# Rework of the weight look-ahead, the choice of projection form and the scheduling of the FFN convolution epilogue

A Trainium2 kernel in Tile, reviewed for correctness before it was run.

## The reference

~~~python
import math
import jax
import jax.numpy as jnp
from jax import lax
import numpy as np
D_MODEL = 2048
BATCH = 1
SEQ = 256
DEPTH = 2
N_MIXERS = 2
N_A_LAYERS = (DEPTH + 1) // 2
N_B_LAYERS = DEPTH // 2
EPS = 1e-6
NEG = -1e30
A_HEAD_DIM = 128
A_HEADS_PER_GROUP = 4
A_PATTERNS = ((128, 1), (512, 4), (2048, 16))
A_N_GROUPS = len(A_PATTERNS)
A_HEADS = A_HEADS_PER_GROUP * A_N_GROUPS
A_QKV_W = A_HEADS * A_HEAD_DIM
A_OUT_W = A_HEADS_PER_GROUP * A_HEAD_DIM
QBLK = 128
CHUNK = 128
B_GROUPS = 12
B_GROUP_W = 128
B_W = B_GROUPS * B_GROUP_W
MEM_LEN = 256
MEM_HEADS = 4
MEM_HEAD_DIM = 128
MEM_W = MEM_HEADS * MEM_HEAD_DIM
A_IN = 3 * A_QKV_W + MEM_W
A_OUT_IN = A_OUT_W + MEM_W
B_IN = 2 * B_W + MEM_W
B_OUT_IN = B_W + MEM_W
FF = 5632
CONV_W = 3
kernel_name = "hybrid_dilated_sgu_memory_encoder"
def rmsnorm(x, g):
    xf = x.astype(jnp.float32)
    y = xf * lax.rsqrt(jnp.mean(xf * xf, axis=-1, keepdims=True) + EPS)
    return (y * g.astype(jnp.float32)).astype(x.dtype)
def alibi_slopes():
    return (2.0 ** (-8.0 * (np.arange(A_HEADS) + 1) / A_HEADS)).astype(np.float32)
def dilated_window_attention(q, k, v, dilation, n_side, slopes):
    B, S, H, E = q.shape
    L = S // dilation
    nblk = -(-L // QBLK)
    Lp = nblk * QBLK
    W = QBLK + 2 * n_side
    qs = q.reshape(B, L, dilation, H, E)
    ks = k.reshape(B, L, dilation, H, E)
    vs = v.reshape(B, L, dilation, H, E)
    qb = jnp.pad(qs, ((0, 0), (0, Lp - L), (0, 0), (0, 0), (0, 0)))
    qb = qb.reshape(B, nblk, QBLK, dilation, H, E)
    pad_k = ((0, 0), (n_side, n_side + Lp - L), (0, 0), (0, 0), (0, 0))
    kp = jnp.pad(ks, pad_k)
    vp = jnp.pad(vs, pad_k)
    idx = np.arange(nblk)[:, None] * QBLK + np.arange(W)[None, :]
    kb = kp[:, idx]
    vb = vp[:, idx]
    s = jnp.einsum('bnqrhe,bnkrhe->bnrhqk', qb.astype(jnp.float32),
                   kb.astype(jnp.float32)) * (E ** -0.5)
    rel = np.arange(W)[None, :] - n_side - np.arange(QBLK)[:, None]
    band = np.abs(rel) <= n_side
    jk = np.arange(nblk)[:, None] * QBLK - n_side + np.arange(W)[None, :]
    valid = (jk >= 0) & (jk < L)
    mask = band[None, :, :] & valid[:, None, :]
    dist = (np.abs(rel) * dilation).astype(np.float32)
    alibi = -slopes[:, None, None] * dist[None]
    s = s + alibi[None, None, None]
    s = jnp.where(mask[None, :, None, None], s, NEG)
    lse = jax.nn.logsumexp(s, axis=-1)
    p = jnp.exp(s - lse[..., None])
    o = jnp.einsum('bnrhqk,bnkrhe->bnqrhe', p, vb.astype(jnp.float32))
    o = o.reshape(B, Lp, dilation, H, E)[:, :L].reshape(B, S, H, E)
    lse = lse.transpose(0, 1, 4, 2, 3).reshape(B, Lp, dilation, H)[:, :L].reshape(B, S, H)
    return o, lse
def mixer_a(proj):
    B, S, _ = proj.shape
    qkv = proj.reshape(B, S, 3, A_N_GROUPS, A_HEADS_PER_GROUP, A_HEAD_DIM)
    slopes_all = jnp.asarray(alibi_slopes())
    outs, lses = [], []
    for g, (window, dilation) in enumerate(A_PATTERNS):
        n_side = (window // 2) // dilation
        sl = slopes_all[g * A_HEADS_PER_GROUP:(g + 1) * A_HEADS_PER_GROUP]
        o, l = dilated_window_attention(qkv[:, :, 0, g], qkv[:, :, 1, g],
                                        qkv[:, :, 2, g], dilation, n_side, sl)
        outs.append(o)
        lses.append(l)
    outs = jnp.stack(outs)
    wts = jax.nn.softmax(jnp.stack(lses), axis=0)
    comb = jnp.sum(wts[..., None] * outs, axis=0)
    return comb.reshape(B, S, A_OUT_W).astype(proj.dtype)
def mixer_b(proj_uv, v_norm_g, w_s, s_bias):
    B, S, _ = proj_uv.shape
    uv = jax.nn.gelu(proj_uv, approximate=False)
    u, v = uv[..., :B_W], uv[..., B_W:]
    v = rmsnorm(v, v_norm_g)
    vc = v.reshape(B, S // CHUNK, CHUNK, B_GROUPS, B_GROUP_W)
    mixed = jnp.einsum('gpq,bcqge->bcpge', w_s, vc) + s_bias.T[None, None, :, :, None]
    return u * mixed.reshape(B, S, B_W)
def memory_cross_attention(qm, mem_n, w_kv):
    B, S, _ = qm.shape
    M = mem_n.shape[1]
    kv = jnp.einsum('bmd,df->bmf', mem_n, w_kv).reshape(B, M, 2, MEM_HEADS, MEM_HEAD_DIM)
    q = qm.reshape(B, S, MEM_HEADS, MEM_HEAD_DIM).astype(jnp.float32)
    k = kv[:, :, 0].astype(jnp.float32)
    v = kv[:, :, 1].astype(jnp.float32)
    s = jnp.einsum('bshe,bmhe->bhsm', q, k) * (MEM_HEAD_DIM ** -0.5)
    p = jax.nn.softmax(s, axis=-1)
    o = jnp.einsum('bhsm,bmhe->bshe', p, v)
    return o.reshape(B, S, MEM_W).astype(qm.dtype)
def conv_ffn(h, w_up, conv_w, conv_b, w_down):
    a = jnp.einsum('bsd,df->bsf', h, w_up)
    ap = jnp.pad(a, ((0, 0), (1, 1), (0, 0)))
    a = ap[:, :-2] * conv_w[0] + ap[:, 1:-1] * conv_w[1] + ap[:, 2:] * conv_w[2] + conv_b
    gate, val = a[..., :FF], a[..., FF:]
    return jnp.einsum('bsf,fd->bsd', jax.nn.gelu(gate, approximate=False) * val, w_down)
def setup_inputs(seed: int = 0) -> dict:
    key = jax.random.key(seed)
    ks = jax.random.split(key, 20)
    def nrm(k, shape, scale):
        return jax.random.normal(k, shape, jnp.float32) * scale
    D = D_MODEL
    return {
        "x": nrm(ks[0], (BATCH, SEQ, D), 1.0),
        "mem": nrm(ks[1], (BATCH, MEM_LEN, D), 1.0),
        "mix_norm_g": 1.0 + nrm(ks[2], (DEPTH, D), 0.02),
        "ffn_norm_g": 1.0 + nrm(ks[3], (DEPTH, D), 0.02),
        "mem_norm_g": 1.0 + nrm(ks[4], (DEPTH, D), 0.02),
        "w_mem_kv": nrm(ks[5], (DEPTH, D, 2 * MEM_W), D ** -0.5),
        "a_w_in": nrm(ks[6], (N_A_LAYERS, D, A_IN), D ** -0.5),
        "a_w_out": nrm(ks[7], (N_A_LAYERS, A_OUT_IN, D), A_OUT_IN ** -0.5),
        "b_w_in": nrm(ks[8], (N_B_LAYERS, D, B_IN), D ** -0.5),
        "b_v_norm_g": 1.0 + nrm(ks[9], (N_B_LAYERS, B_W), 0.02),
        "b_w_s": nrm(ks[10], (N_B_LAYERS, B_GROUPS, CHUNK, CHUNK), CHUNK ** -0.5),
        "b_s_bias": 1.0 + nrm(ks[11], (N_B_LAYERS, B_GROUPS, CHUNK), 0.02),
        "b_w_out": nrm(ks[12], (N_B_LAYERS, B_OUT_IN, D), B_OUT_IN ** -0.5),
        "ffn_w_up": nrm(ks[13], (DEPTH, D, 2 * FF), D ** -0.5),
        "ffn_conv_w": nrm(ks[14], (DEPTH, CONV_W, 2 * FF), CONV_W ** -0.5),
        "ffn_conv_b": nrm(ks[15], (DEPTH, 2 * FF), 0.02),
        "ffn_w_down": nrm(ks[16], (DEPTH, FF, D), FF ** -0.5),
        "final_norm_g": 1.0 + nrm(ks[17], (D,), 0.02),
    }
def reference(x, mem, mix_norm_g, ffn_norm_g, mem_norm_g, w_mem_kv, a_w_in, a_w_out,
              b_w_in, b_v_norm_g, b_w_s, b_s_bias, b_w_out, ffn_w_up, ffn_conv_w,
              ffn_conv_b, ffn_w_down, final_norm_g):
    for i in range(DEPTH):
        h = rmsnorm(x, mix_norm_g[i])
        mem_n = rmsnorm(mem, mem_norm_g[i])
        j = i // N_MIXERS
        if i % N_MIXERS == 0:
            proj = jnp.einsum('bsd,df->bsf', h, a_w_in[j])
            tok = mixer_a(proj[..., :3 * A_QKV_W])
            mem_out = memory_cross_attention(proj[..., 3 * A_QKV_W:], mem_n, w_mem_kv[i])
            w_out = a_w_out[j]
        else:
            proj = jnp.einsum('bsd,df->bsf', h, b_w_in[j])
            tok = mixer_b(proj[..., :2 * B_W], b_v_norm_g[j], b_w_s[j], b_s_bias[j])
            mem_out = memory_cross_attention(proj[..., 2 * B_W:], mem_n, w_mem_kv[i])
            w_out = b_w_out[j]
        cat = jnp.concatenate([tok, mem_out], axis=-1)
        x = x + jnp.einsum('bsf,fd->bsd', cat, w_out)
        h = rmsnorm(x, ffn_norm_g[i])
        x = x + conv_ffn(h, ffn_w_up[i], ffn_conv_w[i], ffn_conv_b[i], ffn_w_down[i])
    return rmsnorm(x, final_norm_g)
_drawn_inputs = setup_inputs
def setup_inputs(seed=0):
    import zlib
    import numpy as np
    out = dict(_drawn_inputs(seed))
    spreads = {}
    factors = {'mix_norm_g': 3.373,
     'mem_norm_g': 8.0,
     'b_v_norm_g': 27.246,
     'b_s_bias': 29.713,
     'final_norm_g': 7.958,
     'ffn_norm_g': 8.0,
     'ffn_conv_b': 8.0}
    for name, (base, spread) in spreads.items():
        noise = np.random.default_rng([zlib.crc32(name.encode()), seed]).standard_normal(out[name].shape)
        drawn = base * np.exp(spread * noise) if base else spread * noise
        out[name] = jnp.asarray(drawn.astype(out[name].dtype))
    for name, factor in factors.items():
        out[name] = (out[name] * factor).astype(out[name].dtype)
    return out
~~~

## The kernel before

This version passed the check below.

~~~python
from contextlib import ExitStack
from functools import partial
import concourse.bass as bass
import concourse.tile as tile
from concourse import mybir
from concourse._compat import with_exitstack
from concourse.masks import make_identity
F16 = mybir.dt.float16
F32 = mybir.dt.float32
I32 = mybir.dt.int32
AF = mybir.ActivationFunctionType
ALU = mybir.AluOpType
AX = mybir.AxisListType
P = 128
T = 256
D = 2048
KD = D // P
FF = 5632
FT = FF // P
KC = 4
KB = 8
FG = 512
PW = 2 * P
EPS = 1e-6
NEG = -1e30
NH = 4
NG = 3
BG = 12
E_SCALE = 128 ** -0.5
SLOPES = [2.0 ** (-8.0 * (i + 1) / 12) for i in range(12)]
DILATION = (1, 4, 16)
SIDE = (64, 64, 64)
SW = 64.0
S_CAT = (1.0, 0.25)
S_ACT = 0.125
S_QKV = 16.0
S_P = 16384.0
PIECES, FINE = 1, 4
CX = 4096.0
UP_FORM = (False, True)
IN_FORM = (False, True)
DOWN_K = 32
WARM = (36, 32, 36, 24)
AHEAD = 1
C_MEM, C_MIX, C_FFN, C_FIN, C_BV, C_CW, C_CB = 0, 32, 64, 96, 112, 124, 124 + 528
C_ALL = C_CB + 176
@with_exitstack
def trunk(ctx: ExitStack, tc: tile.TileContext, xT, memT, par, w, wsT, sbias, out):
    nc = tc.nc
    V, S, PE = nc.vector, nc.scalar, nc.tensor
    pool = ctx.enter_context(tc.tile_pool(name="pool", bufs=1))
    wraw = ctx.enter_context(tc.tile_pool(name="wraw", bufs=3))
    wsp = ctx.enter_context(tc.tile_pool(name="wsp", bufs=3))
    wsum = ctx.enter_context(tc.tile_pool(name="wsum", bufs=2))
    tmp = ctx.enter_context(tc.tile_pool(name="tmp", bufs=2))
    acc = ctx.enter_context(tc.tile_pool(name="acc", bufs=3, space=bass.MemoryType.PSUM))
    accb = ctx.enter_context(tc.tile_pool(name="accb", bufs=2, space=bass.MemoryType.PSUM))
    misc = ctx.enter_context(tc.tile_pool(name="misc", bufs=3, space=bass.MemoryType.PSUM))
    x = pool.tile([P, KD, T], F32, name="x")
    xs = pool.tile([P, KD, 2 * T], F16, name="xs")
    xu = pool.tile([P, KD, 2 * T], F16, name="xu")
    prm = pool.tile([P, C_ALL], F32, name="prm")
    ident = pool.tile([P, P], F32, name="ident")
    ident16 = pool.tile([P, P], F16, name="ident16")
    ones = pool.tile([P, P], F32, name="ones")
    busy = pool.tile([P, P], F16, name="busy")
    rm = pool.tile([P, 2], F32, name="rm")
    rmb = pool.tile([P, T], F32, name="rmb")
    km = pool.tile([P, NH, 2 * T], F16, name="km")
    own = {}
    pending = []
    fine = [0]
    def step():
        if pending:
            pending.pop(0)()
    rings = {"raw": [wraw] * 3, "whi": [wsp] * 3}
    more, turns = {}, {"raw": 0, "whi": 0}
    def next_of(name, dtype, ffn=False):
        r = more.get(name, rings[name]) if ffn else rings[name]
        turns[name] = (turns[name] + 1) % len(r)
        return r[turns[name]].tile([P, KC * FG], dtype, name=name)
    plan, ready = [], {}
    def block(*key):
        if key in ready:
            parts = ready.pop(key)
        else:
            assert not plan or plan.pop(0) == key
            parts = (block_t if len(key) == 5 else block_n)(*key)
        while plan and len(ready) < AHEAD:
            k = plan.pop(0)
            ready[k] = (block_t if len(k) == 5 else block_n)(*k)
        step()
        return parts
    def blocks_of(nk, kb):
        return [(k0, min(kb, nk - k0)) for k0 in range(0, nk, kb)]
    def planned(name, pairs, nk, form=lambda g: 0, kb=KB):
        plan.extend((name, g, k0, kc, k0 < form(g)) for g in pairs for k0, kc in blocks_of(nk, kb))
    def planned_n(name, groups):
        plan.extend((name, g, c) for g in groups for c in range(KD // KC))
    def block_n(name, g, c, loads=1, beside=None):
        pieces = FINE if fine[0] > 0 else PIECES
        fine[0] -= 1
        raw = next_of("raw", F32)
        hi = next_of("whi", F16)
        lo = wsp.tile([P, KC * FG], F16, name="wlo")
        src = w[name][g, c].rearrange("p k f -> p (k f)")
        for n in range(loads):
            if beside is not None:
                beside(n)
            f = slice(n * KC * FG // loads, (n + 1) * KC * FG // loads)
            nc.sync.dma_start(out=raw[:, f], in_=src[:, f])
        for n in range(pieces):
            f = slice(n * KC * FG // pieces, (n + 1) * KC * FG // pieces)
            S.activation(hi[:, f], raw[:, f], AF.Copy, scale=SW)
            V.scalar_tensor_tensor(lo[:, f], raw[:, f], SW, hi[:, f], op0=ALU.mult, op1=ALU.subtract)
        return hi.rearrange("p (k f) -> p k f", k=KC), lo.rearrange("p (k f) -> p k f", k=KC)
    def block_t(name, g, k0, kc, form):
        ffn = name[:2] in ("up", "do")
        pieces = max(1, FINE * kc // KB) if fine[0] > 0 else PIECES
        fine[0] -= 1
        raw = next_of("raw", F32, ffn)
        hi = next_of("whi", F16, ffn)
        lo = wsp.tile([P, KC * FG], F16, name="wlo")
        n = 2 * kc * P
        src = w[name][g, k0 * P * PW:(k0 + kc) * P * PW].rearrange("(p x) -> p x", p=P)
        rows = [z[:, :n].rearrange("p (j f) -> p j f", j=2) for z in (raw, hi, lo)]
        nc.sync.dma_start(out=raw[:, :n], in_=src)
        tiles = [z[:, :n].rearrange("p (j k f) -> p j k f", j=2, k=kc) for z in (hi, lo)]
        if not form:
            for i in range(pieces):
                f = slice(i * kc * P // pieces, (i + 1) * kc * P // pieces)
                r, h, l = (z[:, :, f] for z in rows)
                S.activation(h, r, AF.Copy, scale=SW)
                V.scalar_tensor_tensor(l, r, SW, h, op0=ALU.mult, op1=ALU.subtract)
            return tiles
        r, h, l = rows
        s2 = wsum.tile([P, KB * P], F16, name="ws2")
        s41 = wsum.tile([P, KC * FG], F16, name="ws41")
        S.activation(hi[:, :n], raw[:, :n], AF.Copy, scale=SW)
        S.activation(raw[:, :n], raw[:, :n], AF.Copy, scale=SW * CX)
        V.scalar_tensor_tensor(l[:, 0, :], h[:, 0, :], -CX, r[:, 0, :], op0=ALU.mult, op1=ALU.add)
        V.scalar_tensor_tensor(l[:, 1, :], h[:, 1, :], -1.0 - CX, r[:, 1, :], op0=ALU.mult, op1=ALU.add)
        V.tensor_tensor(s2[:, :n // 2], l[:, 1, :], l[:, 0, :], op=ALU.subtract)
        V.tensor_tensor(s41[:, :n].rearrange("p (j f) -> p j f", j=2), h,
                        s2[:, :n // 2].unsqueeze(1).to_broadcast([P, 2, n // 2]), op=ALU.add)
        return tiles + [s2[:, :n // 2].rearrange("p (k f) -> p k f", k=kc),
                        s41[:, :n].rearrange("p (j k f) -> p j k f", j=2, k=kc)]
    def project_t(name, g, act, nk, evac, sums=None, form=0, before=None, kb=KB):
        a = acc.tile([P, FG], F32, name="acc")
        b = accb.tile([P, FG], F32, name="accb") if form else None
        done = [0, 0]
        blocks = blocks_of(nk, kb)
        last = [blocks[-1][0] + blocks[-1][1], min(form, nk)]
        def mm(bank, at, n, weights, moving, stop=False):
            PE.matmul((a, b)[bank][:, at:at + n], weights, moving, start=done[bank] == 0, stop=stop)
            done[bank] = 1
        for c, (k0, kc) in enumerate(blocks):
            if before is not None:
                before(c)
            parts = block(name, g, k0, kc, k0 < form)
            hi, lo = parts[:2]
            end = k0 + kc == nk
            if k0 < form:
                s2, s41 = parts[2:]
                for k in range(kc):
                    mm(0, 0, T, hi[:, 0, k, :], act(k0 + k)[:, :T])
                    mm(0, 0, P, hi[:, 0, k, :], act(k0 + k)[:, T:T + P])
                step()
                for k in range(kc):
                    mm(0, T, T, hi[:, 1, k, :], act(k0 + k)[:, :T])
                    mm(0, T, P, hi[:, 1, k, :], sums(k0 + k)[:, 3 * P:])
                stop = k0 + kc == last[1]
                for k in range(kc):
                    mm(1, 0, P, lo[:, 0, k, :], act(k0 + k)[:, :P])
                for k in range(kc):
                    mm(1, P, P, lo[:, 1, k, :], sums(k0 + k)[:, 2 * P:3 * P])
                for k in range(kc):
                    mm(1, 3 * P, P, s2[:, k, :], sums(k0 + k)[:, P:2 * P])
                for k in range(kc):
                    mm(1, 2 * P, P, s41[:, 1, k, :], sums(k0 + k)[:, :P], stop=stop and k == kc - 1)
                for k in range(kc):
                    mm(0, P, P, s41[:, 0, k, :], act(k0 + k)[:, T + P:], stop=end and k == kc - 1)
                continue
            for j in range(2):
                if j == 1:
                    step()
                for k in range(kc):
                    mm(0, j * T, T, hi[:, j, k, :], act(k0 + k)[:, :T])
                    mm(0, j * T, T, hi[:, j, k, :], act(k0 + k)[:, T:])
                for k in range(kc):
                    mm(0, j * T, T, lo[:, j, k, :], act(k0 + k)[:, :T], stop=end and j == 1 and k == kc - 1)
        if not form:
            evac(g, a.rearrange("p (j t) -> p j t", j=2))
            return
        r = tmp.tile([P, FG], F32, name="wr", bufs=1)
        v = tmp.tile([P, P], F32, name="wv", bufs=1)
        S.activation(r[:, :P], b[:, :P], AF.Copy)
        V.tensor_tensor(v, b[:, 3 * P:], r[:, :P], op=ALU.add)
        V.tensor_tensor(r[:, P:3 * P].rearrange("p (a t) -> p a t", a=2), b[:, P:3 * P].rearrange("p (a t) -> p a t", a=2),
                        v.unsqueeze(1).to_broadcast([P, 2, P]), op=ALU.add)
        V.tensor_tensor(r[:, 3 * P:], b[:, 2 * P:3 * P], r[:, P:2 * P], op=ALU.add)
        V.scalar_tensor_tensor(r, r, 1.0 / CX, a, op0=ALU.mult, op1=ALU.add)
        evac(g, r.rearrange("p (j t) -> p j t", j=2))
    def form_sums(d, a):
        a1, a2, l1, l2 = (a[:, :, i * P:(i + 1) * P] for i in range(4))
        s1, s2, s3, s4 = (d[:, :, i * P:(i + 1) * P] for i in range(4))
        V.scalar_tensor_tensor(s1, l2, CX, a2, op0=ALU.mult, op1=ALU.add)
        V.tensor_tensor(s2, a1, s1, op=ALU.subtract)
        V.tensor_tensor(s3, a2, a1, op=ALU.subtract)
        V.scalar_tensor_tensor(s4, s2, 1.0 / CX, l1, op0=ALU.mult, op1=ALU.add)
    def project_n(name, g, act, nk, evac, before=None, loads=1, beside=None):
        ps = [acc.tile([P, FG], F32, name="acc") for _ in range(2)]
        for c in range(nk // KC):
            if before is not None:
                before(c)
            if c == 0 and beside is not None:
                hi, lo = block_n(name, g, c, loads, beside)
            else:
                hi, lo = block(name, g, c)
            for t in range(2):
                if t == 1:
                    step()
                for k in range(KC):
                    kk = c * KC + k
                    ah = act[:, kk, t * P:(t + 1) * P]
                    al = act[:, kk, T + t * P:T + (t + 1) * P]
                    PE.matmul(ps[t], ah, hi[:, k, :], start=(kk == 0), stop=False)
                    PE.matmul(ps[t], ah, lo[:, k, :], start=False, stop=False)
                    PE.matmul(ps[t], al, hi[:, k, :], start=False, stop=(kk == nk - 1))
        for t in range(2):
            evac(t, ps[t])
    def split(dst, src, scale):
        S.activation(dst[:, :, :T], src, AF.Copy, scale=scale)
        V.scalar_tensor_tensor(dst[:, :, T:2 * T], src, scale, dst[:, :, :T], op0=ALU.mult, op1=ALU.subtract)
    def split_n(hi, lo, src, scale):
        S.activation(hi, src, AF.Copy, scale=scale)
        V.scalar_tensor_tensor(lo, src, scale, hi, op0=ALU.mult, op1=ALU.subtract)
    def split_pair(dst, src):
        split_n(dst[:, :, :T], dst[:, :, T:], src, S_QKV / SW)
    def rsqrt(dst, mean, n):
        s = tmp.tile([P, n], F32, name=f"rq_s{n}", bufs=1)
        q = tmp.tile([P, n], F32, name=f"rq_q{n}", bufs=1)
        S.activation(s, mean, AF.Sqrt)
        V.reciprocal(dst, s)
        V.tensor_tensor(q, dst, dst, op=ALU.mult)
        V.scalar_tensor_tensor(q, q, -0.5, mean, op0=ALU.mult, op1=ALU.mult)
        V.scalar_tensor_tensor(dst, q, 1.5, dst, op0=ALU.add, op1=ALU.mult)
    def keep_clock(n):
        ps = misc.tile([P, FG], F32, name="misc")
        for _ in range(n):
            PE.matmul(ps[:, :P], busy, busy, start=True, stop=True)
    class Squares:
        def add(self, g, src):
            if g == 0:
                self.sum2 = tmp.tile([P, 2, T], F32, name="part", bufs=1)
                S.activation(self.sum2, src, AF.Square)
            else:
                sq = tmp.tile([P, 2, T], F32, name="sq", bufs=1)
                S.activation(sq, src, AF.Square)
                if g == KD // 2 - 1:
                    self.part, self.last = self.sum2[:, 0, :], [self.sum2[:, 1, :], sq[:, 0, :], sq[:, 1, :]]
                else:
                    V.tensor_tensor(self.sum2, self.sum2, sq, op=ALU.add)
            if g == 2:
                S.activation(tmp.tile([P, 1], F32, name="warm"), self.sum2[:, 0, :1], AF.Sqrt)
        def add_chunk(self, c, src, mp):
            if c == 0:
                self.sum4 = mp.tile([P, KC, T], F32, name="sum4", bufs=2)
                S.activation(self.sum4, src, AF.Square)
                return
            sq = mp.tile([P, KC, T], F32, name="sq4")
            S.activation(sq, src, AF.Square)
            V.tensor_tensor(self.sum4, self.sum4, sq, op=ALU.add)
            if c == KD // KC - 1:
                V.tensor_tensor(self.sum4[:, :2, :], self.sum4[:, :2, :], self.sum4[:, 2:, :], op=ALU.add)
                self.part, self.last = self.sum4[:, 0, :], [self.sum4[:, 1, :]]
        def rstd(self, r_tok, idle=False):
            if idle:
                keep_clock(WARM[1])
            ps = misc.tile([P, FG], F32, name="misc")
            parts = [self.part] + self.last
            for i, sq in enumerate(parts):
                for t in range(2):
                    PE.matmul(ps[:, t:t + 1], sq[:, t * P:(t + 1) * P], ones[:, :1], start=(i == t == 0), stop=(i == len(parts) - 1 and t == 1))
            if idle:
                keep_clock(WARM[2])
            mean = tmp.tile([P, 2], F32, name="mean")
            V.tensor_scalar(mean, ps[:, :2], 1.0 / D, EPS, op0=ALU.mult, op1=ALU.add)
            rsqrt(r_tok, mean, 2)
    def over_partitions(r_tok):
        dg = tmp.tile([P, 2, P], F32, name="dg", bufs=1)
        V.tensor_scalar(dg[:, 0, :], ident, r_tok[:, 0:1], None, op0=ALU.mult)
        S.activation(dg[:, 1, :], ident, AF.Copy, scale=r_tok[:, 1:2])
        ps = misc.tile([P, FG], F32, name="misc")
        PE.matmul(ps[:, :T], ones, dg.rearrange("p a t -> p (a t)"), start=True, stop=True)
        return ps[:, :T]
    def norm_split(dst, src, col, squares, halves=False, idle=False):
        r_tok = tmp.tile([P, 2], F32, name="r_tok")
        squares.rstd(r_tok, idle)
        r = over_partitions(r_tok)
        if idle:
            keep_clock(WARM[3])
        for k in range(KD):
            h = tmp.tile([P, T], F32, name="h")
            o, i, s = h, src[:, k, :], r
            if halves:
                o = h.rearrange("p (a t) -> p a t", a=2)
                i, s = (z.rearrange("p (t a) -> p a t", a=2) for z in (i, s))
            V.scalar_tensor_tensor(o, i, prm[:, col + k:col + k + 1], s, op0=ALU.mult, op1=ALU.mult)
            split(dst[:, k:k + 1, :], h.unsqueeze(1), 1.0)
    xg = xu.rearrange("p k t -> p (k t)").bitcast(F32).rearrange("p (k t) -> p k t", t=T)
    def norm_ready(squares, idle=False):
        r_tok = tmp.tile([P, 2], F32, name="r_tok")
        squares.rstd(r_tok, idle)
        r = over_partitions(r_tok)
        if idle:
            keep_clock(WARM[3])
        k = 0
        for n in (1, 1, 2, 4, 4, 4):
            h = xg[:, k:k + n, :]
            V.tensor_tensor(h, h, r.unsqueeze(1).to_broadcast([P, n, T]), op=ALU.mult)
            split(xs[:, k:k + n, :], h, 1.0)
            k += n
    def sums_later():
        for k in range(0, KD, KC):
            pending.append(lambda: None)
            pending.append(lambda k=k: form_sums(xu[:, k:k + KC, :], xs[:, k:k + KC, :]))
    def k_out(g, src):
        a = tmp.tile([P, 2, T], F32, name="ja", bufs=1)
        V.tensor_tensor(a, src, rmb.unsqueeze(1).to_broadcast([P, 2, T]), op=ALU.mult)
        split_n(km[:, 2 * g:2 * g + 2, :T], km[:, 2 * g:2 * g + 2, T:], a, 1.0)
    def v_out(t, ps):
        split_n(own["v"][:, t, 0, :], own["v"][:, t, 1, :], ps, rm[:, t:t + 1])
    def own_tiles(p, rows=None):
        own["v"] = p.tile([P, 2, 2, FG], F16, name="vm")
        own["q"] = p.tile([P, NH, 2 * T], F16, name="qm")
        own["m"] = p.tile([P, KD, 2 * T], F16, name="ms") if rows is None else rows
    at = []
    def products(out, pairs):
        pairs = [(a[i], b[j]) for a, b in pairs for i, j in ((0, 0), (0, 1), (1, 0))]
        for n, (a, b) in enumerate(pairs):
            PE.matmul(out, a, b, start=(n == 0), stop=(n == len(pairs) - 1))
    def softmax(dst, s, scale, n):
        m = tmp.tile([P, n], F32, name=f"sm_m{n}")
        l = tmp.tile([P, n], F32, name=f"sm_l{n}")
        r = tmp.tile([P, n], F32, name=f"sm_r{n}")
        e = s
        if n > 1:
            e = at[-1].tile([P, FG], F32, name="s").rearrange("p (n f) -> p n f", n=n)
        V.tensor_reduce(m, s, axis=AX.X, op=ALU.max)
        V.tensor_scalar(m, m, -scale, None, op0=ALU.mult)
        for i in range(n):
            S.activation(e[:, i, :], s[:, i, :], AF.Exp, bias=m[:, i:i + 1], scale=scale, accum_out=l[:, i:i + 1])
        V.tensor_scalar(l, l, 1.0 / S_P, None, op0=ALU.mult)
        V.reciprocal(r, l)
        for i in range(n):
            split_n(dst[:, 0, i, :], dst[:, 1, i, :], e[:, i, :], r[:, i:i + 1])
    def transposed(blocks):
        pT = at[-1].tile([P, 8, P], F16, name="pT")
        ps = misc.tile([P, FG], F32, name="misc").bitcast(F16).rearrange("p (b t) -> p b t", b=8)
        for b in range(8):
            PE.transpose(ps[:, b, :], blocks[b], ident16)
        S.activation(pT, ps, AF.Copy)
        return pT
    def mem_attention(cat, k0, scale):
        pf, pT = {}, {}
        qm, vm = own["q"], own["v"]
        def scores(h):
            ps = misc.tile([P, FG], F32, name="misc")
            for t in range(2):
                q = [qm[:, h, i * T + t * P:i * T + (t + 1) * P] for i in range(2)]
                k = [km[:, h, i * T:(i + 1) * T] for i in range(2)]
                products(ps[:, t * T:(t + 1) * T], [(q, k)])
            pf[h] = at[-1].tile([P, 2, 2, T], F16, name="pf")
            softmax(pf[h], ps.rearrange("p (t s) -> p t s", t=2), E_SCALE / (S_QKV * S_QKV), 2)
        def turn(h):
            pT[h] = transposed([pf[h][:, i, t, m * P:(m + 1) * P] for i in range(2) for m in range(2) for t in range(2)])
        def values(h):
            po = misc.tile([P, FG], F32, name="misc")
            products(po[:, :T], [([vm[:, m, i, h * P:(h + 1) * P] for i in range(2)],
                                  [pT[h][:, i * 4 + m * 2:i * 4 + m * 2 + 2, :].rearrange("p a t -> p (a t)")
                                   for i in range(2)]) for m in range(2)])
            split(cat[:, k0 + h:k0 + h + 1, :], po[:, :T].unsqueeze(1), scale / (S_QKV * S_P))
        s, t, v = ([partial(f, h) for h in range(NH)] for f in (scores, turn, values))
        return [s[0], s[1], t[0], s[2], v[0], t[1], s[3], v[1], t[2], v[2], t[3], v[3]]
    def residual(name, act, nk, scale, squares, halves=False, last=False, sums=None, form=lambda g: 0, gain=None):
        def add_out(g, src):
            xx = x[:, 2 * g:2 * g + 2, :]
            if halves:
                for j in range(2):
                    o = xx[:, j, :].rearrange("p (t a) -> p a t", a=2)
                    V.scalar_tensor_tensor(o, src[:, j, :].rearrange("p (a t) -> p a t", a=2), scale, o, op0=ALU.mult, op1=ALU.add)
            else:
                V.scalar_tensor_tensor(xx, src, scale, xx, op0=ALU.mult, op1=ALU.add)
            squares.add(g, xx)
            for j in range(2 if gain is not None else 0):
                k = 2 * g + j
                S.activation(xg[:, k, :], x[:, k, :], AF.Copy, scale=prm[:, gain + k:gain + k + 1])
            if last:
                for j in range(2):
                    k = 2 * g + j
                    S.activation(x[:, k, :], x[:, k, :], AF.Copy, scale=prm[:, C_FIN + k:C_FIN + k + 1])
        for g in range(KD // 2):
            project_t(name, g, act, nk, add_out, sums, form(g))
    xact, xsum = lambda k: xs[:, k, :], lambda k: xu[:, k, :]
    def ffn(i, squares):
        with tc.tile_pool(name=f"ffw{i}", bufs=1) as fw, tc.tile_pool(name=f"ffr{i}", bufs=2) as fwr, \
                tc.tile_pool(name=f"ffn{i}", bufs=1) as fp, tc.tile_pool(name=f"fft{i}", bufs=2) as ft:
            sums_later()
            more.update(raw=rings["raw"] + [fwr, fwr], whi=rings["whi"] + [fw])
            act = fp.tile([P, FT, 2 * T], F16, name="act")
            gate = {}
            for g in range(FT):
                half = g % 2
                o = gate[half] = ft.tile([P, 2, T], F32, name=f"conv{half}", bufs=2 - half)
                before, after = (ft.tile([P, 2, T], F32, name=f"tap{z}", bufs=1) for z in (0, 2))
                def conv(g, src, half=half, o=o, before=before, after=after):
                    for j in range(2):
                        f = half * FT + g - half + j
                        cw = C_CW + i * 264 + f
                        tap = [prm[:, cw + z * 88:cw + z * 88 + 1] for z in range(3)]
                        cb = prm[:, C_CB + i * 88 + f:C_CB + i * 88 + f + 1]
                        S.activation(o[:, j, :], src[:, j, :], AF.Identity, bias=cb, scale=tap[1])
                        S.activation(before[:, j, :], src[:, j, :], AF.Copy, scale=tap[0])
                        S.activation(after[:, j, :], src[:, j, :], AF.Copy, scale=tap[2])
                    V.tensor_tensor(o[:, :, 1:], o[:, :, 1:], before[:, :, :T - 1], op=ALU.add)
                    V.tensor_tensor(o[:, :, :T - 1], o[:, :, :T - 1], after[:, :, 1:], op=ALU.add)
                    if half == 0:
                        S.activation(o, o, AF.Gelu)
                    else:
                        V.tensor_tensor(gate[0], gate[0], o, op=ALU.mult)
                        split(act[:, g - 1:g + 1, :], gate[0], S_ACT)
                project_t(f"up{i}", g, xact, KD, conv, xsum, up_form(g))
            room = lambda k, n=KC: (xs, xu)[k // KD][:, k % KD:k % KD + n, :]
            for k in range(0, DOWN_K, KC):
                pending.append(lambda k=k: form_sums(room(k), act[:, k:k + KC, :]))
            residual(f"down{i}", lambda k: act[:, k, :], FT, 1.0 / (SW * S_ACT), squares, last=i == 1,
                     sums=lambda k: room(k, 1)[:, 0, :], form=down_form)
            more.clear()
    def mixer_a(later):
        with tc.tile_pool(name="ma", bufs=1) as mp, tc.tile_pool(name="mat", bufs=2) as mt:
            at.append(mt)
            cat = mp.tile([P, 2 * NH, 2 * T], F16, name="cat")
            v = mp.tile([P, 2, 2, NH * NG * P], F16, name="v")
            dist = mp.tile([P, 3, P], F32, name="dist")
            near = mp.tile([P, 3, P], F32, name="near")
            comb = mp.tile([P, 2, P], F32, name="comb")
            def masks():
                di = mt.tile([P, FG], F32, name="s").bitcast(I32)[:, :3 * P].rearrange("p (a t) -> p a t", a=3)
                dj = mt.tile([P, FG], F32, name="s").bitcast(I32)[:, :P]
                nc.gpsimd.iota(di, pattern=[[-1, 3], [-2, P]], base=T + 1, channel_multiplier=2)
                V.tensor_copy(dist, di)
                V.tensor_scalar(dist, dist, float(-T), None, op0=ALU.add)
                S.activation(dist, dist, AF.Abs)
                V.tensor_scalar(near, dist, float(SIDE[0]), NEG, op0=ALU.is_gt, op1=ALU.mult)
                for g in (1, 2):
                    V.tensor_scalar(dj, di[:, 1, :], DILATION[g] - 1, None, op0=ALU.bitwise_and)
                    V.tensor_scalar(comb[:, g - 1, :], dj, 0.0, NEG, op0=ALU.is_gt, op1=ALU.mult)
            def v_out(g):
                def f(t, ps):
                    c = slice(g * FG, (g + 1) * FG)
                    split_n(v[:, t, 0, c], v[:, t, 1, c], ps, S_QKV / SW)
                return f
            pending.extend(mem_attention(cat, 0, S_CAT[0]) + [masks] + later)
            sums_later()
            assert len(pending) <= 24
            for g in range(3):
                project_n("ainv", g, xs, KD, v_out(g))
            qk, bias = {}, {}
            def qk_out(g, src):
                h, r = divmod(2 * (g - 2), 2 * NG)
                if r == 0:
                    qk[h] = mt.tile([P, 2 * NG, 2 * T], F16, name="qk")
                split_pair(qk[h][:, r:r + 2, :], src)
            cols = (((1, 0), (2, 0), (0, 0), (0, 1)), ((0, 0), (0, 1), (1, 1), (2, 1)))
            pf, pT, po = {}, {}, {}
            def scores(h, t):
                if t == 0:
                    bias[h] = mt.tile([P, 6, P], F32, name="bias", bufs=1)
                    for o, d, z, g in ((slice(0, 2), slice(0, 2), near[:, 0:2, :], 0),
                                       (slice(2, 3), slice(1, 2), comb[:, 0:1, :], 1),
                                       (slice(3, 4), slice(1, 2), comb[:, 1:2, :], 2),
                                       (slice(4, 6), slice(1, 3), near[:, 1:3, :], 0)):
                        V.scalar_tensor_tensor(bias[h][:, o, :], dist[:, d, :], -SLOPES[g * NH + h], z,
                                               op0=ALU.mult, op1=ALU.add)
                ps = misc.tile([P, FG], F32, name="misc")
                b = 0
                while b < 4:
                    g, a = cols[t][b]
                    n = 2 if g == 0 else 1
                    q = [qk[h][:, g, i * T + t * P:i * T + (t + 1) * P] for i in range(2)]
                    k = [qk[h][:, NG + g, i * T + a * P:i * T + (a + n) * P] for i in range(2)]
                    products(ps[:, b * P:(b + n) * P], [(q, k)])
                    b += n
                s = mt.tile([P, FG], F32, name="s").unsqueeze(1)
                V.scalar_tensor_tensor(s[:, 0, :], ps, E_SCALE / (S_QKV * S_QKV),
                                       bias[h][:, 2 - 2 * t:6 - 2 * t, :].rearrange("p b t -> p (b t)"),
                                       op0=ALU.mult, op1=ALU.add)
                pf[h, t] = mt.tile([P, 2, 1, FG], F16, name="pf")
                softmax(pf[h, t], s, 1.0, 1)
            def turn(h, t):
                pT[h, t] = transposed([pf[h, t][:, i, 0, b * P:(b + 1) * P] for i in range(2) for b in range(4)])
            def values(h, t):
                if t == 0:
                    po[h] = misc.tile([P, FG], F32, name="misc")
                products(po[h][:, t * P:(t + 1) * P],
                         [([v[:, a, i, (h * NG + g) * P:(h * NG + g + 1) * P] for i in range(2)],
                           [pT[h, t][:, i * 4 + b, :] for i in range(2)]) for b, (g, a) in enumerate(cols[t])])
                if t == 1:
                    split(cat[:, NH + h:NH + h + 1, :], po[h][:, :T].unsqueeze(1), S_CAT[0] / (S_QKV * S_P))
            done = 0
            for g in range(2 * NH * NG // 2):
                project_t("ain", 2 + g, xact, KD, qk_out, xsum, in_form(2 + g))
                while done < NH and (done + 1) * 2 * NG <= (g + 1) * 2:
                    first, mid, end = ([partial(f, done, t) for t in range(2)] for f in (scores, turn, values))
                    wait = [] if done == NH - 1 else [lambda: None]
                    pending.extend(first[:1] + wait + first[1:] + wait + mid[:1] + wait + mid[1:] + end)
                    done += 1
            fine[0] = 8
            project_t("kvk", 0, mact, KD, k_out, kb=KC)
            squares = Squares()
            residual("aout", lambda k: cat[:, k, :], 2 * NH, 1.0 / (SW * S_CAT[0]), squares, halves=True, gain=C_FFN)
            return squares
    def mixer_b():
        with tc.tile_pool(name="mb", bufs=1) as mp:
            cat = mp.tile([P, BG + NH, 2 * T], F16, name="cat")
            cu = mp.tile([P, BG + NH, 2 * T], F16, name="cu")
            v = mp.tile([P, 2, BG * P], F32, name="v")
            vs = xu.rearrange("p k c -> p (k c)")[:, :4 * BG * P].rearrange("p (t i c) -> p t i c", t=2, i=2)
            ws = next_of("raw", F32)[:, :BG * P]
            wss = mp.tile([P, 2, BG * P], F16, name="wss")
            sb = mp.tile([P, BG, P], F32, name="sb")
            bv = mp.tile([P, BG], F32, name="bv")
            nc.sync.dma_start(out=ws, in_=wsT.rearrange("p g q -> p (g q)"))
            nc.sync.dma_start(out=sb, in_=sbias)
            split_n(wss[:, 0, :], wss[:, 1, :], ws, SW)
            V.tensor_scalar(bv, prm[:, C_BV:C_BV + BG], 1.0 / (SW * S_QKV), None, op0=ALU.mult)
            def v_out(g):
                def f(t, ps):
                    S.activation(v[:, t, g * FG:(g + 1) * FG], ps, AF.Gelu, scale=1.0 / SW)
                return f
            for g in range(2):
                project_t("bin", g, xact, KD, qm_out)
            with tc.tile_pool(name="mbm", bufs=2) as mm:
                at.append(mm)
                pending.extend(mem_attention(cat, BG, S_CAT[1]))
                for g in range(3):
                    project_n("binv", g, xs, KD, v_out(g))
            with tc.tile_pool(name="mbt", bufs=2) as mt:
                ss = mt.tile([P, 2], F32, name="ss")
                rs = mt.tile([P, 2], F32, name="rs")
                ws = next_of("raw", F32)[:, :BG * P]
                for t in range(2):
                    S.activation(ws, v[:, t, :], AF.Square, accum_out=ss[:, t:t + 1])
                V.tensor_scalar(ss, ss, 1.0 / (BG * P), EPS, op0=ALU.mult, op1=ALU.add)
                rsqrt(rs, ss, 2)
                V.tensor_scalar(rs, rs, S_QKV, None, op0=ALU.mult)
                for c in range(3):
                    for t in range(2):
                        f = slice(c * FG, (c + 1) * FG)
                        split_n(vs[:, t, 0, f], vs[:, t, 1, f], v[:, t, f], rs[:, t:t + 1])
                for g in range(BG // 2):
                    o = mt.tile([P, 2, T], F32, name="u")
                    def u_out(z, src, o=o, g=g):
                        S.activation(o, src, AF.Gelu, scale=1.0 / SW)
                        pm = misc.tile([P, FG], F32, name="misc")
                        for j in range(2):
                            ff = slice((2 * g + j) * P, (2 * g + j + 1) * P)
                            for c in range(2):
                                products(pm[:, j * T + c * P:j * T + (c + 1) * P], [([vs[:, c, i, ff] for i in range(2)], [wss[:, i, ff] for i in range(2)])])
                        mx = mt.tile([P, 2, T], F32, name="mx")
                        for j in range(2):
                            f = 2 * g + j
                            V.scalar_tensor_tensor(mx[:, j, :].rearrange("p (c t) -> p c t", c=2), pm[:, j * T:(j + 1) * T].rearrange("p (c t) -> p c t", c=2),
                                                   bv[:, f:f + 1],
                                                   sb[:, f:f + 1, :].to_broadcast([P, 2, P]), op0=ALU.mult, op1=ALU.add)
                        V.tensor_tensor(o, o, mx, op=ALU.mult)
                    project_t("bin", 2 + g, xact, KD, u_out)
                    split(cat[:, g * 2:(g + 1) * 2, :], o, S_CAT[1])
                squares = Squares()
                for k in range(0, BG + NH, KC):
                    pending.append(lambda k=k: form_sums(cu[:, k:k + KC, :], cat[:, k:k + KC, :]))
                residual("bout", lambda k: cat[:, k, :], BG + NH, 1.0 / (SW * S_CAT[1]), squares, gain=C_FFN + KD,
                         sums=lambda k: cu[:, k, :], form=bout_form)
                return squares
    up_form = lambda g: KD if g > 1 and UP_FORM[g % 2] else 0
    in_form = lambda g: KD if g > 1 and IN_FORM[g % 2] else 0
    bout_form = lambda g: BG + NH if g in (2, 4, 6) else 0
    down_form = lambda g: DOWN_K if g > 0 else 0
    V.memset(busy, 1.0)
    make_identity(nc, ident)
    V.tensor_copy(ident16, ident)
    V.memset(ones, 1.0)
    S.activation(tmp.tile([P, 1], F32, name="warm"), ones[:, :1], AF.Sqrt)
    keep_clock(WARM[0])
    mact = lambda k: own["m"][:, k, :]
    saved = tc.dram_tile([P, KD * 2 * T], F16, name="saved")
    def qm_out(g, src):
        split_pair(own["q"][:, 2 * g:2 * g + 2, :], src)
    def mem_again(c):
        again = next_of("raw", F32).rearrange("p (k t) -> p k t", k=KB)
        nc.sync.dma_start(out=again, in_=memT[:, c * KB:(c + 1) * KB, :])
        for n in range(KB):
            k = c * KB + n
            ms = own["m"]
            split_n(ms[:, k, :T], ms[:, k, T:], again[:, n, :], prm[:, C_MEM + KD + k:C_MEM + KD + k + 1])
        if c == 1:
            nc.gpsimd.dma_start(out=saved, in_=own["m"].rearrange("p k t -> p (k t)"))
    with tc.tile_pool(name="own0", bufs=1) as op:
        own_tiles(op)
        with tc.tile_pool(name="sums", bufs=1) as sums:
            mraw = sums.tile([P, KD, T], F32, name="mraw")
            nc.sync.dma_start(out=prm[:, :C_CW], in_=par[:, :C_CW])
            msq, xsq = Squares(), Squares()
            fine[0] = 12
            def mem_in(c, a, b):
                nc.sync.dma_start(out=mraw[:, a:b, :], in_=memT[:, a:b, :])
                for k in range(a, b):
                    split_n(own["m"][:, k, :T], own["m"][:, k, T:], mraw[:, k, :], prm[:, C_MEM + k:C_MEM + k + 1])
                if b % KC == 0:
                    msq.add_chunk(c, mraw[:, c * KC:b, :], sums)
            def x_in(c):
                nc.sync.dma_start(out=x[:, c * 4:(c + 1) * 4, :], in_=xT[:, c * 4:(c + 1) * 4, :])
                xsq.add_chunk(c, x[:, c * 4:(c + 1) * 4, :], sums)
                if c == 3:
                    norm_split(xs, x, C_MIX, xsq, halves=True)
            def mem_ahead(c):
                if c > 0:
                    mem_in(c, c * KC, (c + 1) * KC)
                if c == 3:
                    msq.rstd(rm)
                    V.tensor_scalar(rm, rm, S_QKV / SW, None, op0=ALU.mult)
                    S.activation(rmb, over_partitions(rm), AF.Copy)
            project_n("kv0v", 0, own["m"], KD, v_out, before=mem_ahead, loads=4, beside=lambda n: mem_in(0, n, n + 1))
            for g in range(2):
                project_t("kv0k", g, mact, KD, k_out, before=lambda c, g=g: x_in(2 * g + c))
            nc.sync.dma_start(out=prm[:, C_CW:], in_=par[:, C_CW:])
            planned("ain", range(2), KD)
            planned_n("ainv", range(3))
            planned("ain", range(2, 2 + NH * NG), KD, in_form)
            planned("kvk", range(1), KD, kb=KC)
            planned("aout", range(KD // 2), 2 * NH)
            planned("kvl", range(1), KD)
            planned("up0", range(FT), KD, up_form)
            planned("down0", range(KD // 2), FT, down_form)
            planned_n("kvv", range(1))
            planned("bin", range(2), KD)
            planned_n("binv", range(3))
            planned("bin", range(2, 8), KD)
            planned("bout", range(KD // 2), BG + NH, bout_form)
            planned("up1", range(FT), KD, up_form)
            planned("down1", range(KD // 2), FT, down_form)
            for g in range(2):
                project_t("ain", g, xact, KD, qm_out)
            V.tensor_scalar(prm[:, C_CW:C_CB], prm[:, C_CW:C_CB], 1.0 / SW, None, op0=ALU.mult)
        squares = mixer_a([partial(mem_again, c) for c in range(2)])
        fine[0] = 8
        norm_ready(squares)
        project_t("kvl", 0, mact, KD, lambda g, src: k_out(1, src))
    squares = Squares()
    ffn(0, squares)
    with tc.tile_pool(name="own1", bufs=1) as op:
        own_tiles(op, xu)
        nc.gpsimd.dma_start(out=xu.rearrange("p k t -> p (k t)"), in_=saved)
        fine[0] = 8
        norm_split(xs, x, C_MIX + KD, squares)
        project_n("kvv", 0, own["m"], KD, v_out)
        squares = mixer_b()
    fine[0] = 8
    norm_ready(squares, idle=True)
    squares = Squares()
    ffn(1, squares)
    r_tok = tmp.tile([P, 2], F32, name="r_tok")
    squares.rstd(r_tok, True)
    r = over_partitions(r_tok)
    k = 0
    for n in (1, 3, 4, 4, 4):
        V.tensor_tensor(x[:, k:k + n, :], x[:, k:k + n, :], r.unsqueeze(1).to_broadcast([P, n, T]), op=ALU.mult)
        nc.sync.dma_start(out=out[:, k:k + n, :], in_=x[:, k:k + n, :])
        k += n
def kernel(**inputs):
    import numpy as np
    import concourse.bacc as bacc
    from concourse.bass_utils import run_bass_kernel_spmd as run
    a = {k: np.asarray(v) for k, v in inputs.items()}
    def blocks(m, kc=KC):
        k, f = m.shape
        fw = KC * FG // kc
        return np.ascontiguousarray(m.reshape(k // (kc * P), kc, P, f // fw, fw).transpose(3, 0, 2, 1, 4))
    def cols(v):
        return v.reshape(-1, P).T
    def rows_t(m):
        return np.ascontiguousarray(m.T.reshape(KD, P, T).transpose(1, 0, 2))
    def take(m, parts):
        return np.concatenate([m[:, s:e] for s, e in parts], axis=1)
    def pairs(m, kb=KB):
        k, f = m.shape
        parts = []
        for k0 in range(0, k, kb * P):
            b = m[k0:k0 + kb * P].reshape(-1, P, f // PW, 2, P).transpose(2, 1, 3, 0, 4)
            parts.append(b.reshape(f // PW, -1))
        return np.ascontiguousarray(np.concatenate(parts, axis=1))
    win, bin_, kv = a["a_w_in"][0], a["b_w_in"][0], a["w_mem_kv"]
    hd = lambda which, g, h: (which * 1536 + (g * NH + h) * P, which * 1536 + (g * NH + h + 1) * P)
    order = [(4608, 5120)]
    for h in range(NH):
        order += [hd(0, g, h) for g in range(NG)] + [hd(1, g, h) for g in range(NG)]
    arrays = {"w_ain": pairs(take(win, order))}
    arrays["w_ainv"] = blocks(take(win, [hd(2, g, h) for h in range(NH) for g in range(NG)]))
    arrays["w_bin"] = pairs(take(bin_, [(3072, 3584), (0, 1536)]))
    arrays["w_binv"] = blocks(take(bin_, [(1536, 3072)]))
    arrays["w_aout"] = pairs(np.concatenate([a["a_w_out"][0][512:], a["a_w_out"][0][:512]]))
    arrays["w_bout"] = pairs(a["b_w_out"][0])
    arrays["w_kv0k"] = pairs(kv[0][:, :FG])
    arrays["w_kv0v"] = blocks(kv[0][:, FG:])
    arrays["w_kvk"] = pairs(kv[1][:, :PW], KC)
    arrays["w_kvl"] = pairs(kv[1][:, PW:FG])
    arrays["w_kvv"] = blocks(kv[1][:, FG:])
    up = [s for g in range(FF // PW) for s in ((g * PW, (g + 1) * PW), (FF + g * PW, FF + (g + 1) * PW))]
    for i in range(2):
        arrays[f"w_up{i}"] = pairs(take(a["ffn_w_up"][i], up))
        arrays[f"w_down{i}"] = pairs(a["ffn_w_down"][i])
    arrays["xT"] = rows_t(a["x"][0])
    arrays["memT"] = rows_t(a["mem"][0])
    par = [cols(a[n][i]) for n in ("mem_norm_g", "mix_norm_g", "ffn_norm_g") for i in range(2)]
    par += [cols(a["final_norm_g"]), cols(a["b_v_norm_g"][0])]
    par += [cols(a["ffn_conv_w"][i][q]) for i in range(2) for q in range(3)]
    par += [cols(a["ffn_conv_b"][i]) for i in range(2)]
    arrays["par"] = np.ascontiguousarray(np.concatenate(par, axis=1))
    arrays["wsT"] = np.ascontiguousarray(a["b_w_s"][0].transpose(2, 0, 1))
    arrays["sbias"] = np.ascontiguousarray(np.broadcast_to(a["b_s_bias"][0][None], (P, BG, P)))
    nc = bacc.Bacc("TRN2", target_bir_lowering=False, num_devices=1)
    ap = {n: nc.dram_tensor(n, v.shape, mybir.dt.from_np(v.dtype), kind="ExternalInput").ap()
          for n, v in arrays.items()}
    out = nc.dram_tensor("outT", (P, KD, T), F32, kind="ExternalOutput").ap()
    with tile.TileContext(nc) as tc:
        trunk(tc, ap["xT"], ap["memT"], ap["par"], {n[2:]: v for n, v in ap.items() if n.startswith("w_")},
              ap["wsT"], ap["sbias"], out)
    r = run(nc, [arrays], core_ids=[0])
    o = r.results[0]["outT"]
    return np.ascontiguousarray(o.transpose(1, 0, 2).reshape(D, T).T)[None]
~~~

## The change

The change rebalances engine load in a two-layer encoder. Two out of three of the q/k projections now use the reduced-product form instead of one in two, and the first copy of that form's recombination moves from ScalarE to VectorE. Weight blocks are no longer fetched one ahead inside a single FFN projection, only across the boundary between projections. The tail of the FFN convolution (tap adds, GELU, gating and fp16 split) is queued and issued after the next group's first weight block, so that weight preparation goes first on VectorE and ScalarE.

~~~diff
--- before.py
+++ after.py
@@ -37,12 +37,11 @@
 S_P = 16384.0
 PIECES, FINE = 1, 4
 CX = 4096.0
 UP_FORM = (False, True)
-IN_FORM = (False, True)
+IN_FORM = (False, True, True)
 DOWN_K = 32
 WARM = (36, 32, 36, 24)
-AHEAD = 1
 C_MEM, C_MIX, C_FFN, C_FIN, C_BV, C_CW, C_CB = 0, 32, 64, 96, 112, 124, 124 + 528
 C_ALL = C_CB + 176
 @with_exitstack
 def trunk(ctx: ExitStack, tc: tile.TileContext, xT, memT, par, w, wsT, sbias, out):
@@ -79,15 +78,17 @@
         r = more.get(name, rings[name]) if ffn else rings[name]
         turns[name] = (turns[name] + 1) % len(r)
         return r[turns[name]].tile([P, KC * FG], dtype, name=name)
     plan, ready = [], {}
+    behind = []
+    in_ffn = lambda name: name[:2] in ("up", "do")
     def block(*key):
         if key in ready:
             parts = ready.pop(key)
         else:
             assert not plan or plan.pop(0) == key
             parts = (block_t if len(key) == 5 else block_n)(*key)
-        while plan and len(ready) < AHEAD:
+        if plan and not ready and not (key[0] == plan[0][0] and in_ffn(key[0])):
             k = plan.pop(0)
             ready[k] = (block_t if len(k) == 5 else block_n)(*k)
         step()
         return parts
@@ -114,9 +115,9 @@
             S.activation(hi[:, f], raw[:, f], AF.Copy, scale=SW)
             V.scalar_tensor_tensor(lo[:, f], raw[:, f], SW, hi[:, f], op0=ALU.mult, op1=ALU.subtract)
         return hi.rearrange("p (k f) -> p k f", k=KC), lo.rearrange("p (k f) -> p k f", k=KC)
     def block_t(name, g, k0, kc, form):
-        ffn = name[:2] in ("up", "do")
+        ffn = in_ffn(name)
         pieces = max(1, FINE * kc // KB) if fine[0] > 0 else PIECES
         fine[0] -= 1
         raw = next_of("raw", F32, ffn)
         hi = next_of("whi", F16, ffn)
@@ -157,8 +158,10 @@
         for c, (k0, kc) in enumerate(blocks):
             if before is not None:
                 before(c)
             parts = block(name, g, k0, kc, k0 < form)
+            while behind:
+                behind.pop()()
             hi, lo = parts[:2]
             end = k0 + kc == nk
             if k0 < form:
                 s2, s41 = parts[2:]
@@ -193,9 +196,9 @@
             evac(g, a.rearrange("p (j t) -> p j t", j=2))
             return
         r = tmp.tile([P, FG], F32, name="wr", bufs=1)
         v = tmp.tile([P, P], F32, name="wv", bufs=1)
-        S.activation(r[:, :P], b[:, :P], AF.Copy)
+        V.tensor_copy(r[:, :P], b[:, :P])
         V.tensor_tensor(v, b[:, 3 * P:], r[:, :P], op=ALU.add)
         V.tensor_tensor(r[:, P:3 * P].rearrange("p (a t) -> p a t", a=2), b[:, P:3 * P].rearrange("p (a t) -> p a t", a=2),
                         v.unsqueeze(1).to_broadcast([P, 2, P]), op=ALU.add)
         V.tensor_tensor(r[:, 3 * P:], b[:, 2 * P:3 * P], r[:, P:2 * P], op=ALU.add)
@@ -422,16 +425,19 @@
                         cb = prm[:, C_CB + i * 88 + f:C_CB + i * 88 + f + 1]
                         S.activation(o[:, j, :], src[:, j, :], AF.Identity, bias=cb, scale=tap[1])
                         S.activation(before[:, j, :], src[:, j, :], AF.Copy, scale=tap[0])
                         S.activation(after[:, j, :], src[:, j, :], AF.Copy, scale=tap[2])
-                    V.tensor_tensor(o[:, :, 1:], o[:, :, 1:], before[:, :, :T - 1], op=ALU.add)
-                    V.tensor_tensor(o[:, :, :T - 1], o[:, :, :T - 1], after[:, :, 1:], op=ALU.add)
-                    if half == 0:
-                        S.activation(o, o, AF.Gelu)
-                    else:
-                        V.tensor_tensor(gate[0], gate[0], o, op=ALU.mult)
-                        split(act[:, g - 1:g + 1, :], gate[0], S_ACT)
+                    def rest(g=g, half=half, o=o, before=before, after=after):
+                        V.tensor_tensor(o[:, :, 1:], o[:, :, 1:], before[:, :, :T - 1], op=ALU.add)
+                        V.tensor_tensor(o[:, :, :T - 1], o[:, :, :T - 1], after[:, :, 1:], op=ALU.add)
+                        if half == 0:
+                            S.activation(o, o, AF.Gelu)
+                        else:
+                            V.tensor_tensor(gate[0], gate[0], o, op=ALU.mult)
+                            split(act[:, g - 1:g + 1, :], gate[0], S_ACT)
+                    behind.append(rest)
                 project_t(f"up{i}", g, xact, KD, conv, xsum, up_form(g))
+            behind.pop()()
             room = lambda k, n=KC: (xs, xu)[k // KD][:, k % KD:k % KD + n, :]
             for k in range(0, DOWN_K, KC):
                 pending.append(lambda k=k: form_sums(room(k), act[:, k:k + KC, :]))
             residual(f"down{i}", lambda k: act[:, k, :], FT, 1.0 / (SW * S_ACT), squares, last=i == 1,
@@ -583,9 +589,9 @@
                 residual("bout", lambda k: cat[:, k, :], BG + NH, 1.0 / (SW * S_CAT[1]), squares, gain=C_FFN + KD,
                          sums=lambda k: cu[:, k, :], form=bout_form)
                 return squares
     up_form = lambda g: KD if g > 1 and UP_FORM[g % 2] else 0
-    in_form = lambda g: KD if g > 1 and IN_FORM[g % 2] else 0
+    in_form = lambda g: KD if g > 1 and IN_FORM[g % 3] else 0
     bout_form = lambda g: BG + NH if g in (2, 4, 6) else 0
     down_form = lambda g: DOWN_K if g > 0 else 0
     V.memset(busy, 1.0)
     make_identity(nc, ident)
~~~

## The check

The check is the build for the chip, then a run in the instruction-level simulator with its race detector on. The run must end, and the outputs must be finite and agree with the reference within bounds. The ways it can end:

A. it passes
B. a data race: two accesses to the same memory (SBUF, PSUM or DRAM) that nothing orders, a PSUM bank conflict among them
C. a semaphore race: a wait that different increments can meet, or an increment or clear that is not ordered with a wait and can change what the wait sees
D. deadlock or hang: instructions wait on each other for ever, whether the build finds the cycle, the simulator stops, or the run times out
E. NaN or inf turns up in an output or on the way
F. wrong values: finite, but they differ from the reference by more than the check allows
G. a read of memory that was never written or still holds another tile's data, or an access out of bounds
H. the build refuses the kernel: no space, an operand or instruction that the hardware rules do not allow, or a check of the builder such as low-precision accumulation
I. the chip stops the program with an error

## The review, before the run

**Deferred epilogue, the riskiest part.** `conv` now ends with `behind.append(rest)`. The closure runs in the next `project_t`, after its first `block(...)`. It binds `g`, `half`, `o`, `before` and `after` as defaults, but it looks up `gate[0]` when it is called.

Trace `up0`:
- g=0: `gate[0]` is tile G0. `conv(0)` queues `rest(0)`.
- g=1: `gate[1]` is a conv1 tile. Inside `project_t`, `rest(0)` runs and uses only its bound `o`, so G0 holds the GELU. `conv(1)` queues `rest(1)`.
- g=2: the top of the loop runs `o = gate[half] = ft.tile(...)` with half 0, so `gate[0]` becomes the new tile G2. Only then does `project_t` run `rest(1)`, which issues `V.tensor_tensor(gate[0], gate[0], o, op=ALU.mult)`.

That instruction reads G2. G2's only intended producer is `conv(2)`, which is issued at the end of this same `project_t`. The in-place multiply is therefore G2's first access and first write. It receives a slot there and reads whatever the slot held.

conv0 has two slots. The `ft` pool is opened after the `own0`, `sums`, `ma` and `mat` pools closed, so the bytes are either an old tile's or unwritten. The simulator refuses a read of either, though it fills the second with NaN.

The dependency tracker cannot repair this, because in program order the read precedes every producer. The same happens for g=1,3,…,41, which is 21 of the 22 gate/value pairs. Only g=43 is right, since `behind.pop()()` after the loop finds G42 still in `gate[0]`. In the old code the multiply ran inside `conv(g)`, before the reassignment.

**Other tiles of the epilogue.** tap0, tap2 and conv1 have one slot each. The next group's tile objects are created before `rest(g)` runs, but they are first written by `conv(g+1)`, after `rest(g)` in program order. The slice `act[:, g - 1:g + 1, :]` uses the bound g. Safe.

**Look-ahead.** The plan order is kept: a block that was not prefetched is popped by `plan.pop(0) == key`. Boundaries such as kvl→up0, up0→down0 and down0→kvv still prefetch one block. At most two blocks are live, against three wlo slots and two each of ws2 and ws41. No slot cycle found.

**IN_FORM.** The planned key and `project_t` both use `in_form(2 + g)`, so they agree. The form now starts at g=2, so the sums in `xu` must be complete by then. Pending holds 12+1+2+8 = 23 items, and `ainv` gives 3·4·2 = 24 steps. Safe.

**FFN sums.** Eight items are pending and groups 0 and 1 of `up` give eight steps; the first form group is 3. For `down`, eight items meet twelve steps in group 0. The last `rest` is issued before those items are queued. Safe.

**PSUM.** The pools use 3+2+3 = 8 banks, unchanged; the Trainium skill's "PSUM — Partial Sum Buffer" gives 8 banks per partition. `V.tensor_copy(r[:, :P], b[:, :P])` has one PSUM input and writes SBUF. The same page allows VectorE one tensor input from PSUM, and the later adds also keep to one. Safe.

**SBUF space, semaphores.** No tile was added or enlarged. All waits are generated by the framework.

**Numerics.** The extra form groups use the scheme already used in `up`, so any drift is small.

**Least trust:** `gate[0]` inside `rest`. If the stale read were tolerated, NaN or wrong values would follow, but the read comes first.

Chances: A 2%, B 2%, C 1%, D 4%, E 11%, F 6%, G 68%, H 5%, I 1%.

Forecast: G.

## The result

The version read memory that it had not written, or went out of bounds.

~~~text
RuntimeError: Attempt to read data for sbuf tensor conv0_4988 (id: 415) accessed memory that's potentially conflicting with
  - qk_3439 (line 479, id: 307)
~~~

## The repair

A later version passed the same check. Against the failing version:

~~~diff
--- before.py
+++ after.py
@@ -426,14 +426,14 @@
                         S.activation(o[:, j, :], src[:, j, :], AF.Identity, bias=cb, scale=tap[1])
                         S.activation(before[:, j, :], src[:, j, :], AF.Copy, scale=tap[0])
                         S.activation(after[:, j, :], src[:, j, :], AF.Copy, scale=tap[2])
-                    def rest(g=g, half=half, o=o, before=before, after=after):
+                    def rest(g=g, half=half, o=o, before=before, after=after, first=gate[0]):
                         V.tensor_tensor(o[:, :, 1:], o[:, :, 1:], before[:, :, :T - 1], op=ALU.add)
                         V.tensor_tensor(o[:, :, :T - 1], o[:, :, :T - 1], after[:, :, 1:], op=ALU.add)
                         if half == 0:
                             S.activation(o, o, AF.Gelu)
                         else:
-                            V.tensor_tensor(gate[0], gate[0], o, op=ALU.mult)
-                            split(act[:, g - 1:g + 1, :], gate[0], S_ACT)
+                            V.tensor_tensor(first, first, o, op=ALU.mult)
+                            split(act[:, g - 1:g + 1, :], first, S_ACT)
                     behind.append(rest)
                 project_t(f"up{i}", g, xact, KD, conv, xsum, up_form(g))
             behind.pop()()
~~~

## Which parts matter

Each of these was run through the same check:

- only the part of the repair at lines 429 to 429 (from `def rest(g=g, half=half, o=o, before=before, after=after):`) of the failing version: read memory that it had not written, or went out of bounds, as before

## Why

The fault is a name that is looked up too late. `gate` is a dictionary of which the loop in `ffn` rebinds one entry on every trip: `o = gate[half] = ft.tile([P, 2, T], F32, name=f"conv{half}", bufs=2 - half)`. The old `conv` ran the whole epilogue inside the evacuation of its own group, so on an odd trip `gate[0]` was still the gate tile of the trip before. The change moves that epilogue into `rest`, queues it with `behind.append(rest)`, and runs it in the next `project_t` after its first `block(...)`. `rest` froze `g`, `half`, `o`, `before` and `after` as default arguments, but left `gate[0]` as a lookup at call time.

The order of events, counted from g=0:

- Trip 0 sets `gate[0]` to a first conv0 tile, which `conv` fills.
- Trip 1 runs the deferred `rest` of group 0, which puts the GELU into that tile, then fills conv1 and queues the `rest` of group 1.
- Trip 2 first rebinds `gate[0]` to a new conv0 tile and then enters `project_t`. There the `rest` of group 1 issues `V.tensor_tensor(gate[0], gate[0], o, op=ALU.mult)` on the new tile. Its intended first writer, the `S.activation(o[:, j, :], ...)` of group 2, comes later in the same `project_t`.

The in-place multiply is thus the first access to the new tile. It gives the tile its slot and reads it at once. No dependency can help, because no earlier instruction writes this tile.

The message fits. It names a conv0 tile as the one read and `qk_3439` as the conflict. `qk` tiles exist only in `mixer_a`, in pool `mat`, which closes before `ffn(0, squares)` opens `fft0`. conv0 has two slots, so the second conv0 tile can get bytes that no conv0 tile has written yet, which still belong to the old `qk`. This points to trip 2, but the message does not state the trip.

The GELU result in the first gate tile is never multiplied either, so the data flow is wrong apart from the refused read. The same holds for every odd group from 1 to 41. Group 43 is right, because `behind.pop()()` after the loop finds its own gate tile still bound.

The repair adds `first=gate[0]` to the defaults and uses `first` in the multiply and in `split`. The default is evaluated when `conv` executes the `def`. At that point `gate[0]` is the preceding gate tile for an odd group and the group's own tile for an even one. The multiply now reads the tile that holds the GELU.

This is a cure: the repaired version passed the whole check, values included. The default alone, with the two body lines still saying `gate[0]`, failed in the same way. So binding the tile is not enough; the uses must go through the bound name. The two body lines alone would leave `first` undefined in `ffn` (not run).

The rest of the change stays in the version that passed: the look-ahead rule, `IN_FORM`, `V.tensor_copy` in place of the ScalarE copy, and the deferral itself. None of it is enough to cause the failure; the deferral does so only together with the late lookup.

The evidence does not settle which trip the tool stopped at, what message the partial run printed, or what values would have come out had the read been let through.

## On a chip

By the code it would do harm on a chip as well. The multiply and the `split` after it would work on whatever bytes lay in the new tile's slot, and the gate tile that holds the GELU would not be the one read, so for 21 of the 22 gate/value pairs `act` could be right only if that slot happened to hold the same bytes. No chip run is shown.

## The review in hindsight

The review was right on both the letter and the line. The deciding step was to separate what the closure freezes from what it looks up: "it looks up `gate[0]` when it is called". It then followed trips 0, 1 and 2 and saw that the rebinding at the top of the loop comes before the deferred call inside `project_t`.

It chose G over NaN or wrong values by noting that the multiply would be the new tile's first access, and that the pool reuses bytes of closed pools. The tool's conflict with a `qk` tile bears that out. Its count of 21 pairs that name the wrong gate tile and one that names the right one follows from the code.

The places it called safe, among them the look-ahead, the 23 pending items against 24 steps, the PSUM banks and the single PSUM operand, all remain in the repaired version that passed.

## What to carry to other kernels

When work is moved into a closure that runs in a later loop trip, list every name in its body and ask whether the loop rebinds it before the call; dictionary entries need this as much as loop variables. Capture the tile object when the closure is made, and check that the body uses the captured name: here the default argument alone left the outcome as before. A tile whose first instruction in code order is an in-place read-modify-write is a sign that the wrong tile is being named or that its first write is missing.
